# A change to a kernel

A Trainium2 kernel in raw Bass. Each change is traced through the code before it is run; then its result is given, and at the end why.

## The inputs

From the reference program:

~~~python
D_MODEL = 2048
BATCH = 1
SEQ = 256
DEPTH = 1
DEC_BATCH = 8
DEC_SEQ = 1
PAST_LEN = 1024
PAGE_SIZE = 128
A_HEADS = 8
A_DH = 128
A_W = A_HEADS * A_DH
MOBA_BLOCK = 256
MOBA_TOPK = 3
MOBA_Q_CHUNK = 32
T5_BUCKETS = 32
T5_MAX_DIST = 128
R_HEADS = 4
R_DK = 256
R_DV = 256
R_KW = R_HEADS * R_DK
R_VW = R_HEADS * R_DV
RET_CHUNK = 128
RET_ROPE_BASE = 10000.0
M_HEADS = 4
M_DH = 256
M_W = M_HEADS * M_DH
N_MEM = 256
D_FF = 5632
EPS = 1e-6
NEG_INF = -1e30
IN_SECTIONS = (A_W, A_W, A_W, R_KW, R_KW, R_VW, R_VW, M_W)
SPLIT_POINTS = tuple(int(s) for s in np.cumsum(IN_SECTIONS)[:-1])
IN_COLS = int(sum(IN_SECTIONS))
kernel_name = "hybrid_moba_retention_memory_decoder_step"
_drawn_inputs = setup_inputs
def setup_inputs(seed: int = 0) -> dict:
    key = jax.random.key(seed)
    ks = iter(jax.random.split(key, 48))
    n_pages = PAST_LEN // PAGE_SIZE
    used = DEC_BATCH * n_pages
    n_pool = used + used // 4
    def nrm(shape, scale):
        return jax.random.normal(next(ks), shape, jnp.float32) * scale
    def gain(shape):
        return 1.0 + nrm(shape, 0.05)
    page_table = jax.random.permutation(next(ks), n_pool)[:used].reshape(DEC_BATCH, n_pages).astype(jnp.int32)
    return {
        "x_prompt": nrm((BATCH, SEQ, D_MODEL), 1.0),
        "x_sample": nrm((DEC_BATCH, DEC_SEQ, D_MODEL), 1.0),
        "mem_prompt": nrm((BATCH, N_MEM, D_MODEL), 1.0),
        "cache_k": nrm((DEPTH, n_pool, PAGE_SIZE, A_HEADS, A_DH), 1.0),
        "cache_v": nrm((DEPTH, n_pool, PAGE_SIZE, A_HEADS, A_DH), 1.0),
        "cache_mem_k": nrm((DEPTH, DEC_BATCH, N_MEM, M_HEADS, M_DH), 1.0),
        "cache_mem_v": nrm((DEPTH, DEC_BATCH, N_MEM, M_HEADS, M_DH), 1.0),
        "state_ret": nrm((DEPTH, DEC_BATCH, R_HEADS, R_DK, R_DV), 0.1),
        "page_table": page_table,
        "t5_table": nrm((T5_BUCKETS, A_HEADS), 0.5),
        "ffn1_norm": gain((DEPTH, D_MODEL)),
        "ffn1_w1": nrm((DEPTH, D_MODEL, D_FF), D_MODEL ** -0.5),
        "ffn1_w3": nrm((DEPTH, D_MODEL, D_FF), D_MODEL ** -0.5),
        "ffn1_w2": nrm((DEPTH, D_FF, D_MODEL), D_FF ** -0.5),
        "mix_norm": gain((DEPTH, D_MODEL)),
        "mem_norm": gain((DEPTH, D_MODEL)),
        "w_in": nrm((DEPTH, D_MODEL, IN_COLS), D_MODEL ** -0.5),
        "w_mem_kv": nrm((DEPTH, D_MODEL, 2 * M_W), D_MODEL ** -0.5),
        "w_gate": nrm((DEPTH, D_MODEL, 3 * D_MODEL), D_MODEL ** -0.5),
        "b_gate": nrm((DEPTH, 3 * D_MODEL), 0.1),
        "w_br_moba": nrm((DEPTH, A_W, D_MODEL), A_W ** -0.5),
        "w_br_ret": nrm((DEPTH, R_VW, D_MODEL), R_VW ** -0.5),
        "w_br_mem": nrm((DEPTH, M_W, D_MODEL), M_W ** -0.5),
        "w_out": nrm((DEPTH, D_MODEL, D_MODEL), D_MODEL ** -0.5),
        "ffn2_norm": gain((DEPTH, D_MODEL)),
        "ffn2_w1": nrm((DEPTH, D_MODEL, D_FF), D_MODEL ** -0.5),
        "ffn2_w3": nrm((DEPTH, D_MODEL, D_FF), D_MODEL ** -0.5),
        "ffn2_w2": nrm((DEPTH, D_FF, D_MODEL), D_FF ** -0.5),
        "final_norm": gain((D_MODEL,)),
    }
def setup_inputs(seed=0):
    import zlib
    import numpy as np
    out = dict(_drawn_inputs(seed))
    spreads = {}
    factors = {'b_gate': 4.43, 'ffn2_norm': 3.003}
    for name, (base, spread) in spreads.items():
        noise = np.random.default_rng([zlib.crc32(name.encode()), seed]).standard_normal(out[name].shape)
        drawn = base * np.exp(spread * noise) if base else spread * noise
        out[name] = jnp.asarray(drawn.astype(out[name].dtype))
    for name, factor in factors.items():
        out[name] = (out[name] * factor).astype(out[name].dtype)
    return out
~~~

## The kernel

This version passes the check below. Parts that the changes do not touch are left out, as marked.

~~~python
import numpy as np
import concourse.bass as bass
import concourse.mybir as mybir
F32 = mybir.dt.float32
F32R = mybir.dt.float32r
I32 = mybir.dt.int32
ALU = mybir.AluOpType
ACT = mybir.ActivationFunctionType
AX = mybir.AxisListType
P = 128
D_MODEL, SEQ, DEC, PAST, PAGE = 2048, 256, 8, 1024, 128
A_HEADS, A_DH, MOBA_BLOCK, MOBA_TOPK, T5_BUCKETS, T5_MAX_DIST = 8, 128, 256, 3, 32, 128
R_HEADS, R_DK, R_DV, ROPE_BASE = 4, 256, 256, 10000.0
M_HEADS, M_DH, N_MEM = 4, 256, 256
BR_W = 1024
D_FF, EPS, NEG_INF = 5632, 1e-6, -1e30
N = SEQ + DEC
KT = D_MODEL // P
BT = BR_W // P
UK, UC = 8, 256
NPAGES = PAST // PAGE
N_BLOCKS = PAST // MOBA_BLOCK
HID = 16
FFN_BLOCKS = [(0, 16), (16, 16), (32, 12)]
B_MEM = 0
# ... lines 26 to 32 stand in the diff
B_END = B_FFN2 + FFN_BODIES
C_QA, C_QR, C_QM = 0, 3 * BR_W, 7 * BR_W
# ... lines 35 to 64 left out
def build(nc, d, o, sem, PS, block):
    base = -(-nc.sbuf_base // 64) * 64
    def at(name, shape, offset, dt=F32):
        return nc.alloc_sbuf_tensor_at(name, [P, *shape], dt, offset=base + offset)
    ROWT = N * 4
    A_X = 0
    A_H = A_X + KT * ROWT
    A_HID = A_H + 2 * KT * ROWT
    A_RAW = A_HID + 2 * HID * ROWT
    A_SPLIT = A_RAW + 4 * UK * UC * 4
    A_EV = A_SPLIT + 4 * UK * UC * 4
    A_SMALL = A_EV + 8 * ROWT
    A_MID = A_SMALL + 1856
    xT = at("xT", [KT, N], A_X)
    hH = at("hH", [KT, N], A_H, F32R)
    hL = at("hL", [KT, N], A_H + KT * ROWT, F32R)
# ... lines 81 to 85 left out
    EV = at("EV", [8, N], A_EV)
    off = A_SMALL
    def small(name, shape, dt=F32):
# ... lines 89 to 96 left out
    ptab = small("ptab", [DEC * NPAGES], I32)
# ... lines 98 to 102 left out
    MX = small("MX", [2, 2, 2])
    G_FFN1, G_MIX, G_MEM, G_FFN2, G_FINAL, G_BIAS = 0, 16, 32, 48, 64, 80
# ... lines 105 to 113 left out
    T8 = BT * ROWT
    HB = A_HID + 2 * BT * ROWT
    orH = at("orH", [BT, N], A_HID, F32R)
    orL = at("orL", [BT, N], A_HID + T8, F32R)
# ... lines 118 to 131 left out
    orS2 = at("orS2", [BT, DEC], HB + 2 * ROWT + 64 + 4096 + 8192 + 256)
    state = [at("state0", [R_HEADS, 2, R_DV], A_MID + 3 * T8),
# ... lines 134 to 158 stand in the diff
    qmS = at("qmS", [BR_W], A_MID + T8 + 16384)
    kvM = at("kvM", [4, BR_W], A_MID + T8)
# ... lines 161 to 167 stand in the diff
    t5row = at("t5row", [2 * SEQ], A_EV + 5184)
    def dec_tiles(kind, where, pages, heads):
# ... lines 170 to 182 left out
    DA = dec_tiles("A", DEC_A, NPAGES, A_HEADS)
# ... lines 184 to 190 stand in the diff
    silu_ready, prod_ready, hid_hi = sem("silu_ready"), sem("prod_ready"), sem("hid_hi")
    sig_ready, merge_step = sem("sig_ready"), sem("merge_step")
    rot_step = sem("rot_step")
# ... lines 194 to 201 stand in the diff
    stored = sem("stored")
    kept = sem("kept")
    turned, turn_out = sem("turned"), sem("turn_out")
    att_ps, att_sb, o_ps, o_sq, ms_ps, ms_ev, r_done, kd_ready, s_ps, s_out = map(sem, (
# ... lines 206 to 210 left out
    s_scaled, s_new, s_read, s_back, os_out = sem("s_scaled"), sem("s_new"), sem("s_read"), [
        sem(f"s_back{p}") for p in range(2)], sem("os_out")
    a_s, a_p, a_max, a_exp, a_norm, a_pt, a_ptc, a_o, a_hi, a_lo = map(sem, (
        "a_s", "a_p", "a_max", "a_exp", "a_norm", "a_pt", "a_ptc", "a_o", "a_hi", "a_lo"))
    bias_in = [sem(f"bias_in{p}") for p in range(2)]
    t5_ps, t5_ready = sem("t5_ps"), sem("t5_ready")
    kv_full = [sem(f"kv_full{s}") for s in range(4)]
    kv_used = [sem(f"kv_used{s}") for s in range(4)]
    qb_in = [sem(f"qb_in{s}") for s in range(2)]
    kq_ready = sem("kq_ready")
    gate_ps, sum_ps, d_sb, d_exp, d_max, d_maxall, d_logit = map(sem, (
# ... lines 222 to 228 stand in the diff
        turns.append((name, srcs, rows, width, dest))
# ... lines 230 to 244 left out
    def turn_samples(name, src, dest):
        for g in range(2):
            turn(name, [(src[:, 4 * g + k, SEQ:N], k) for k in range(4)], DEC, P,
                 dest[g * 512:(g + 1) * 512])
# ... lines 249 to 252 left out
    class RowDest:
        def __init__(self, t, *ix):
            self.t, self.ix = t, ix
# ... lines 256 to 267 stand in the diff
    for tt in range(2):
# ... lines 269 to 276 left out
    def turns_until(name):
        return turns_of(name)[-1][0] + 1
    def pe_turns(pe, name):
        for q, (_, srcs, rows_out, width, _) in turns_of(name):
            if q >= 2:
                pe.wait_ge(turn_out, q - 1)
            for src, block in srcs:
                n = src.shape[0]
                last = nc.tensor.transpose(PS[0:rows_out, q % 2, block * width:(block + 1) * width],
                                           src, ident[0:n, 0:n])
            last.then_inc(turned, 1)
    def act_turns(act, name):
        for q, (_, srcs, rows_out, width, dest) in turns_of(name):
            act.wait_ge(turned, q + 1)
            nc.scalar.activation(dest, PS[0:rows_out, q % 2, 0:len(srcs) * width].rearrange(
                "p (a c) -> p a c", a=len(srcs)), ACT.Copy).then_inc(turn_out, 1)
    def wait_count(eng, s, n):
        if not (isinstance(n, int) and n <= 0):
            eng.wait_ge(s, n)
    def first_apart(eng, n, body):
        body(0)
        with eng.Fori(1, n) as i:
            body(i)
    def sp_unit(sp, B, c, u, src):
        if not (isinstance(B, int) and B == 0 and c == 0):
            sp.wait_ge(split_ready, 8 * B + 4 * c + u - 3)
        nk = src.shape[0] // P
        sp.dma_start(raw[:, u, 0:nk, :], src.rearrange("(k p) c -> p k c", p=P)).then_inc(raw_full[u], 16)
    def sp_wide(sp, B, W, col):
        for c in range(2):
            for u in range(4):
                sp_unit(sp, B, c, u, W[(u % 2) * UK * P:(u % 2 + 1) * UK * P,
                                       bass.ds(col + 512 * c + UC * (u // 2), UC)])
    def sp_ffn(sp, B0, w1, w3, w2):
        B = B0
        for t0, n in FFN_BLOCKS:
# ... lines 313 to 319 left out
            nk = n // 2
            with sp.Fori(0, 2) as i:
                for c in range(2):
                    for u in range(4):
                        k0 = t0 + (u % 2) * nk
# ... lines 325 to 342 stand in the diff
            act.wait_ge(unit_used, 8 * B + 4 * c + u - 1)
        nc.scalar.activation(splitH[:, u % 2, 0:nk, :], raw[:, u, 0:nk, :], ACT.Copy).then_inc(hi_ready, 1)
    def dve_split(dve, B, c, u, nk=UK):
# ... lines 346 to 348 left out
    def split_body(split, eng, B, evac, nks=(8, 8, 8, 8), last=False):
        for c in range(2):
            split(eng, B, c, 2, nks[2])
            split(eng, B, c, 3, nks[3])
            if not (last and c == 1):
                nB, n_c = (B, 1) if c == 0 else (B + 1, 0)
                split(eng, nB, n_c, 0)
                split(eng, nB, n_c, 1)
            evac(B, c)
    def pe_unit(pe, B, c, u, rhs, tiles, n, start, stop):
        H, L = rhs
# ... lines 360 to 372 left out
    def pe_drained(pe, B):
        pe.wait_ge(set_free[0], B)
        pe.wait_ge(set_free[1], B)
    def pe_wide(pe, B, rhs, n=N, nk=UK):
        for c in range(2):
            pe_step_free(pe, B, c)
            for u in range(4):
                pe_unit(pe, B, c, u, rhs, range((u % 2) * nk, (u % 2 + 1) * nk), n, u % 2 == 0, u % 2 == 1)
    def pe_ffn(pe, B0):
        B = B0
        for _, n in FFN_BLOCKS:
# ... lines 384 to 387 left out
            pe_drained(pe, B)
# ... lines 389 to 405 stand in the diff
        def evac(B, c):
# ... lines 407 to 435 left out
        B, ups = B0, which * FFN_UPS
        on_act = split is act_split
        for blk, (_, n) in enumerate(FFN_BLOCKS):
# ... lines 439 to 454 left out
        src, n, _ = norm_args(name)
# ... lines 456 to 464 left out
        _, n, _ = norm_args(name)
# ... lines 466 to 476 left out
    def dve_norm(dve, link, name, out=None):
        src, n, g = norm_args(name)
# ... lines 479 to 632 left out
    class Kind:
        def __init__(self, name, heads, dt, et, causal, qT, kT, vtok, oH, oL, scale, q0):
            self.name, self.heads, self.dt, self.et, self.causal = name, heads, dt, et, causal
            self.qT, self.kT, self.vtok, self.oH, self.oL, self.scale = qT, kT, vtok, oH, oL, scale
# ... lines 637 to 644 stand in the diff
            if q >= 2:
                pe.wait_ge(a_p, q - 1)
# ... lines 647 to 755 left out
    class Decode:
        def __init__(self, name, pages, heads, kv, qB, t, qscr, base, scale, oT, oL):
            self.name, self.pages, self.heads, self.kv, self.qB, self.t = name, pages, heads, kv, qB, t
# ... lines 759 to 773 stand in the diff
                    n = p * K.pages + g
# ... lines 775 to 801 stand in the diff
                    ).then_inc(kv_used[s], 1)
    def dve_softmax(dve, link, K):
        t = K.t
        w = DEC * K.heads
        S, L = t["S"], t["L"]
# ... lines 807 to 811 left out
                nc.vector.tensor_copy(t["gate"][:, :, n, :], g2[:, :, n, 0, :])
            link(nc.vector.tensor_copy(t["excl"][:, :, 0, :], g2[:, :, 0, 1, :]))
            for n in range(N_BLOCKS):
                last = nc.vector.tensor_tensor(t["gate"][:, :, n, :], t["gate"][:, :, n, :], g2[:, :, n, 1, :], ALU.add)
# ... lines 816 to 823 left out
                    link(nc.vector.tensor_tensor(dst, t["gate"][:, :, m, :], t["gate"][:, :, n, :],
                                                 ALU.is_ge if m < n else ALU.is_gt))
# ... lines 826 to 865 left out
    def act_softmax(act, K):
        act.wait_ge(d_logit, K.q + 1)
        last = nc.scalar.activation(K.t["L"][:, :, :, :], K.t["L"][:, :, :, :], ACT.Exp)
        if K.name == "A":
            last = nc.scalar.activation(K.t["eo"][:, :, :], K.t["om"][:, :, :], ACT.Exp)
        last.then_inc(d_exp, 1)
    def pool_softmax(pool, K):
        pool.wait_ge(d_max, K.q + 1)
        nc.gpsimd.partition_all_reduce(K.t["mx"][:, :, :].rearrange("p b h -> p (b h)"),
                                       K.t["mp"][:, :, :].rearrange("p b h -> p (b h)"), P,
                                       bass.bass_isa.ReduceOp.max).then_inc(d_maxall, 1)
# ... lines 877 to 884 stand in the diff
                             K.t["S"][:, :, :, :].rearrange("p b g h -> p (b g h)"), start=True, stop=True
# ... lines 886 to 889 left out
    def pe_values(pe, K):
# ... lines 891 to 906 left out
    def dve_values(dve, K):
        s = (2 * K.pages - 1) % 4
        with dve.Fori(0, DEC // 2) as i:
            for p in range(2):
                n = K.base + DEC * K.pages + (p + 1) * K.pages - 1
# ... lines 912 to 920 stand in the diff
            link(nc.vector.tensor_tensor(t["o2"][:, :, :], vaS[:, :, :], t["eo"][:, :, :].rearrange("p b h -> p h b"),
# ... lines 922 to 928 stand in the diff
            d4 = dst[:, 4 * c:4 * c + 4, :]
            n = d4.shape[-1]
            nc.scalar.activation(d4, PS[:, 4 * c:4 * c + 4, 0:n], ACT.Copy).then_inc(set_free[c], 1)
        return evac
# ... lines 933 to 938 left out
    def rotate_evac(dve, link, dst, scale):
        def evac(B, c):
# ... lines 941 to 943 left out
            for h in range(2):
# ... lines 945 to 953 left out
                if h == 0:
# ... lines 955 to 1007 stand in the diff
            first_apart(eng, 4, body)
# ... lines 1009 to 1017 left out
    def _(sp):
# ... lines 1019 to 1023 left out
        sp.dma_start(xtok[:, :, :], d["x_prompt"].rearrange("(t p) c -> p t c", p=P)).then_inc(x_in, 16)
        sp.dma_start(stok[0:DEC, :], d["x_sample"]).then_inc(x_in, 16)
        sp_wide(sp, 0, d["w_mem_kv"], 0)
        sp_wide(sp, 1, d["w_mem_kv"], BR_W)
# ... lines 1028 to 1036 stand in the diff
        sp_ffn(sp, B_FFN2, d["ffn2_w1"], d["ffn2_w3"], d["ffn2_w2"])
        y0 = turns_of("y")[0][0]
        sp.wait_ge(turn_out, y0 + 8)
# ... lines 1040 to 1044 left out
    def _(pool):
# ... lines 1046 to 1050 left out
        pool.dma_start(o["mem_v_prompt"].rearrange("(t p) c -> p t c", p=P), mvTok0[:, :, :]).then_inc(stored, 16)
        pool.dma_start(scratch["mv"].rearrange("(t p) c -> p t c", p=P), mvTok0[:, :, :]).then_inc(kept, 16)
# ... lines 1053 to 1059 stand in the diff
        pool.dma_start(decay[:, :, :], d["decay"]).then_inc(decay_in, 16)
        pool.wait_ge(turn_out, turns_until("r"))
        pool.dma_start(scratch["vr"], vrS[0:DEC, :]).then_inc(kept, 16)
# ... lines 1063 to 1070 left out
        pool_states(pool)
# ... lines 1072 to 1084 stand in the diff
        pool.dma_start(o["k_sample"], rows[0:DEC, 0, :]).then_inc(stored, 16)
        pool.dma_start(o["v_sample"], rows[0:DEC, 1, :]).then_inc(stored, 16)
# ... lines 1087 to 1113 stand in the diff
        pe.wait_ge(gain_in, 96)
# ... lines 1115 to 1131 left out
        pe_drained(pe, B_IN)
        pe_norm(pe, "mix")
        pe.wait_ge(norm_done, 3)
        with pe.Fori(0, 4) as i:
            pe_wide(pe, i + B_IN_R, (hH, hL))
        pe_drained(pe, B_IN_A)
        pe_turns(pe, "r")
        pe.wait_ge(turn_out, turns_until("r"))
        pe_retention(pe)
        pe.wait_ge(s_out, R_HEADS)
        pe_states(pe)
        pe.wait_ge(samp_sq, 1)
        for et in range(2):
            last = nc.tensor.matmul(PS[:, 5, 0:R_HEADS * DEC], ones[:, :],
# ... lines 1146 to 1154 stand in the diff
            nc.tensor.matmul(PS[:, 2, A_HEADS * g:A_HEADS * (g + 1)], bkd[0:T5_BUCKETS, g * P:(g + 1) * P],
                             t5w[0:T5_BUCKETS, :], start=True, stop=True)
        nc.tensor.matmul(PS[:, 2, 64:64 + A_HEADS], ones[0:1, :], t5w[0:1, :],
# ... lines 1158 to 1183 stand in the diff
        pe_norm(pe, "ffn2")
# ... lines 1185 to 1191 left out
    def _(act):
# ... lines 1193 to 1214 left out
        act.wait_ge(kept, 48)
        act_retention(act)
        act_states(act)
# ... lines 1218 to 1238 stand in the diff
        act.wait_ge(set_free[1], B_FFN2)
# ... lines 1240 to 1246 left out
    def _(dve):
        link = Link(dve, dve_link)
# ... lines 1249 to 1284 left out
        link(nc.vector.tensor_tensor(orS2[:, :, :], orS2[:, :, :], grT[:, :, SEQ:N], ALU.mult))
# ... lines 1286 to 1323 stand in the diff
        dve.wait_ge(set_free[1], B_FFN2)
# ... lines 1325 to 1361 left out
        PS = ctx.enter_context(nc.psum_tensor("PS", [P, 8, 512], F32))
# ... lines 1363 to 1366 left out
~~~

## The check

Each version is built for the chip and then run in the instruction-level simulator with its race detector on. The run must end, and the outputs must be finite and agree with the reference within bounds. A version can fail by a data race, a semaphore race, a deadlock, NaN or inf, wrong values, a read of memory that it has not written, or a refusal by the build. The simulator fills memory that was never written with NaN and refuses most reads of bytes that still belong to an earlier tile.

## Change 1, to the kernel above

~~~diff
--- before.py
+++ after.py
@@ -26,7 +26,7 @@
 B_FFN1 = B_MEM + 2
 FFN_BODIES = sum(n // 4 + 2 for _, n in FFN_BLOCKS)
 B_IN = B_FFN1 + FFN_BODIES
-B_IN_R, B_IN_A, B_IN_M = B_IN, B_IN + 4, B_IN + 7
+B_IN_R, B_IN_M, B_IN_A = B_IN, B_IN + 4, B_IN + 5
 B_GATE = B_IN + 8
 B_OUT = B_GATE + 12
 B_FFN2 = B_OUT + 2
@@ -134,25 +134,25 @@
              at("state1", [R_HEADS, 2, R_DV], A_MID + 4 * T8 + 8192)]
     sqb = at("sqb", [2, 2, SEQ], A_EV)
     attb = at("attb", [2, 2, SEQ], A_EV + 4096)
-    oaH = at("oaH", [BT, N], HB, F32R)
-    oaL = at("oaL", [BT, N], HB + T8, F32R)
+    oaH = at("oaH", [BT, N], A_MID + 34816, F32R)
+    oaL = at("oaL", [BT, N], A_MID + 34816 + T8, F32R)
     qaT = at("qaT", [BT, N], A_MID)
     kaT = at("kaT", [BT, N], A_MID + T8)
     vaT = at("vaT", [BT, N], A_MID + 2 * T8)
     vaTok = at("vaTok", [2, BR_W], A_MID + 3 * T8)
-    rows = at("rows", [3, BR_W], A_MID + 3 * T8 + 8192)
+    rows = at("rows", [3, BR_W], A_X)
     kaTok = at("kaTok", [2, BR_W], A_EV)
-    bias = at("bias", [2, 2, SEQ], A_MID + 3 * T8 + 8192 + 12288)
-    AD = A_MID + 16384
+    bias = at("bias", [2, 2, SEQ], A_X + 12288)
+    vaS = at("vaS", [BT, DEC], A_MID + 4 * T8)
+    own = at("own", [BT, DEC], A_MID + 4 * T8 + 256)
+    biasD = at("biasD", [NPAGES, A_HEADS], A_MID + 4 * T8 + 512)
     kvA = at("kvA", [4, BR_W], A_MID)
-    qBA = at("qBA", [2, BR_W], AD)
-    SMALL_D = A_MID + 3 * T8 + 8192 + 12288
-    vaS = at("vaS", [BT, DEC], SMALL_D + 4096)
-    own = at("own", [BT, DEC], SMALL_D + 4352)
-    biasD = at("biasD", [NPAGES, A_HEADS], SMALL_D + 4608)
-    DEC_A = A_MID + 3 * T8
-    omH = at("omH", [BT, N], A_MID + 2 * KT * ROWT, F32R)
-    omL = at("omL", [BT, N], A_MID + 2 * KT * ROWT + T8, F32R)
+    qBA = at("qBA", [2, BR_W], A_MID + 16384)
+    DEC_A = A_MID + 24576
+    Sb = at("Sb", [2, NPAGES, A_HEADS], A_EV + 4 * ROWT)
+    accT = at("accT", [KT, N], A_X)
+    omH = at("omH", [BT, N], HB, F32R)
+    omL = at("omL", [BT, N], HB + T8, F32R)
     qmT = at("qmT", [BT, N], A_MID)
     mkT = at("mkT", [BT, N_MEM], A_MID + T8)
     mvTok = at("mvTok", [2, BR_W], A_MID + T8 + 8192)
@@ -161,7 +161,7 @@
     qBM = at("qBM", [2, BR_W], A_MID)
     mgH = at("mgH", [KT, N], A_MID, F32R)
     mgL = at("mgL", [KT, N], A_MID + KT * ROWT, F32R)
-    assert A_MID + 3 * KT * ROWT <= nc.sbuf_usable_end - base
+    assert A_MID + 34816 + 2 * T8 <= nc.sbuf_usable_end - base
     t5w = at("t5w", [A_HEADS], A_EV)
     bkp = at("bkp", [SEQ], A_EV + 64)
     bkd = at("bkd", [PAST], A_EV + 1088)
@@ -184,7 +184,7 @@
     DM = dec_tiles("M", A_EV, 2, M_HEADS)
     scratch = {n: nc.dram_tensor(f"scratch_{n}", list(s), F32, kind="Internal").ap() for n, s in {
         "t5": (A_HEADS, P, 2 * SEQ), "qa": (DEC, BR_W), "vr": (DEC, BR_W), "qm": (DEC, BR_W),
-        "mkT": (P, BT * N_MEM), "mv": (N_MEM, BR_W)}.items()}
+        "mkT": (P, BT * N_MEM), "mv": (N_MEM, BR_W), "x": (P, KT * N)}.items()}
     raw_full = [sem(f"raw_full{u}") for u in range(4)]
     hi_ready, split_ready, unit_used = sem("hi_ready"), sem("split_ready"), sem("unit_used")
     set_free = [sem(f"set_free{c}") for c in range(2)]
@@ -194,8 +194,6 @@
     sq_ready, sq_used, ms_ready, sqrt_ready, norm_rows, norm_hi, norm_done = map(sem, (
         "sq_ready", "sq_used", "ms_ready", "sqrt_ready", "norm_rows", "norm_hi", "norm_done"))
     dve_link = sem("dve_link")
-    ms_in = sem("ms_in")
-    act_link = sem("act_link")
     x_in, mem_in, gain_in, ident_in, rot_in, decay_in, t5_in, pt_in = map(sem, (
         "x_in", "mem_in", "gain_in", "ident_in", "rot_in", "decay_in", "t5_in", "pt_in"))
     ones_set, mk_in = sem("ones_set"), sem("mk_in")
@@ -222,7 +220,8 @@
         "gate_ps", "sum_ps", "d_sb", "d_exp", "d_max", "d_maxall", "d_logit"))
     own_ready, r_all_done, samp_sq, samp_ms, samp_var, samp_sqrt, m_done, a_done = map(sem, (
         "own_ready", "r_all_done", "samp_sq", "samp_ms", "samp_var", "samp_sqrt", "m_done", "a_done"))
-    d_prob, d_o, d_os = sem("d_prob"), sem("d_o"), sem("d_os")
+    d_prob, d_os = sem("d_prob"), sem("d_os")
+    s_in_place, os_copied, x_kept, x_back = sem("s_in_place"), sem("os_copied"), sem("x_kept"), sem("x_back")
     y_sent = sem("y_sent")
     turns = []
     def turn(name, srcs, rows, width, dest):
@@ -256,12 +255,12 @@
         def __getitem__(self, cols):
             return self.t[(slice(0, DEC), *self.ix, cols)].rearrange("p (a c) -> p a c", a=4)
     turn_samples("r", vrT, RowDest(vrS))
+    turn_samples("m", qmT, RowDest(qmS))
     turn_tokens("a", vaT, vaTok)
     turn_tokens("a", kaT, kaTok)
     turn_samples("a", kaT, RowDest(rows, 0))
     turn_samples("a", vaT, RowDest(rows, 1))
     turn_samples("a", qaT, RowDest(rows, 2))
-    turn_samples("m", qmT, RowDest(qmS))
     ytok = at("ytok", [2, D_MODEL], A_MID)
     ystok = at("ystok", [D_MODEL], A_MID + 16384)
     yT = at("yT", [KT, N], A_HID)
@@ -325,18 +324,59 @@
                         sp_unit(sp, i + B, c, u, w2[k0 * P:(k0 + nk) * P,
                                                     bass.ds(i * 1024 + (512 * c + UC * (u // 2)), UC)])
             B += 2
+    BRANCHES = [("w_br_ret", 1, (orH, orL)), ("w_br_mem", 2, (omH, omL)), ("w_br_moba", 0, (oaH, oaL))]
+    def sp_gate_unit(sp, r, i, c, u):
+        name, section, _ = BRANCHES[r]
+        col = i * 2 * UC + UC * c
+        if u < 2:
+            src = d["w_gate"][u * UK * P:(u + 1) * UK * P, bass.ds(col + section * D_MODEL, UC)]
+        else:
+            src = d[name][(3 - u) * 4 * P:(4 - u) * 4 * P]
+            if u == 3 and c == 1:
+                src = src.rearrange("k (i c n) -> k i (c n)", c=2, n=UC)[:, bass.ds(i, 1), UC:]
+                src = src.rearrange("k i n -> k (i n)")
+            else:
+                src = src[:, bass.ds(col, UC)]
+        sp_unit(sp, i + (B_GATE + 4 * r), c, u, src)
+    def sp_page(sp, values, i, i4, c, g):
+        s = g % 4
+        n0 = DKA.base // 4 + values * DEC * NPAGES // 4
+        page = sp.value_load(ptab[0:1, bass.ds(i * 2 * NPAGES + (c * NPAGES + g), 1)],
+                             min_val=0, max_val=d["cache_k"].shape[0] - 1)
+        sp.wait_ge(kv_used[s], i4 + (n0 + 2 * c + g // 4))
+        sp.dma_start(kvA[:, s, :], d["cache_v" if values else "cache_k"][bass.ds(page, 1), :, :].rearrange(
+            "a p c -> (a p) c")).then_inc(kv_full[s], 16)
     def sp_gates(sp):
-        with sp.Fori(0, 4) as i:
-            for s in range(6):
-                b, c, br = s // 2, s % 2, s % 3
-                col = i * 512 + UC * (s // 3)
+        for u in range(4):
+            sp_gate_unit(sp, 0, 0, 0, u)
+        sp.wait_ge(kept, 96)
+        sp.wait_ge(a_lo, A_HEADS + M_HEADS)
+        for r in range(2):
+            def body(i):
+                i4 = i * 4 if isinstance(i, int) else sp.snap(i * 4)
+                for c in range(2):
+                    if r == 0:
+                        sp.wait_ge(kv_used[3], i4 + (DKA.base // 4 + 2 * c - 2))
+                        sp.dma_start(qBA[:, c, :], scratch["qa"][bass.ds(i * 2 + c, 1), :].to_broadcast(
+                            [P, BR_W])).then_inc(qb_in[c], 16)
+                    for u in range(4):
+                        if c == 0:
+                            sp_gate_unit(sp, r, i, 1, u)
+                        elif isinstance(i, int):
+                            sp_gate_unit(sp, r + 1, 0, 0, u)
+                        else:
+                            sp_gate_unit(sp, r, i + 1, 0, u)
+                        sp_page(sp, r, i, i4, c, 2 * u)
+                        sp_page(sp, r, i, i4, c, 2 * u + 1)
+            with sp.Fori(0, 3) as i:
+                body(i)
+            body(3)
+        for u in range(4):
+            sp_gate_unit(sp, 2, 0, 1, u)
+        with sp.Fori(1, 4) as i:
+            for c in range(2):
                 for u in range(4):
-                    if u < 2:
-                        src = d["w_gate"][u * UK * P:(u + 1) * UK * P, bass.ds(col + br * D_MODEL, UC)]
-                    else:
-                        src = d[("w_br_moba", "w_br_ret", "w_br_mem")[br]][
-                            (u - 2) * 4 * P:(u - 1) * 4 * P, bass.ds(col, UC)]
-                    sp_unit(sp, i * 3 + (B_GATE + b), c, u, src)
+                    sp_gate_unit(sp, 2, i, c, u)
     def act_split(act, B, c, u, nk=UK):
         act.wait_ge(raw_full[u], 32 * B + 16 * (c + 1))
         if not (isinstance(B, int) and B == 0 and c == 0 and u < 2):
@@ -389,17 +429,33 @@
             with pe.Fori(0, 2) as i:
                 pe_wide(pe, i + B, (hidH, hidL), nk=n // 2)
             B += 2
-    def pe_gates(pe):
+    def pe_gates(pe, r):
         with pe.Fori(0, 4) as i:
-            for s in range(6):
-                B, c = i * 3 + (B_GATE + s // 2), s % 2
+            for c in range(2):
+                B = i + (B_GATE + 4 * r)
                 pe_step_free(pe, B, c)
-                o_br = ((oaH, oaL), (orH, orL), (omH, omL))[s % 3]
                 for u in range(4):
                     if u < 2:
                         pe_unit(pe, B, c, u, (hH, hL), range(u * UK, (u + 1) * UK), N, u == 0, u == 1)
                     else:
-                        pe_unit(pe, B, c, u, o_br, range((u - 2) * 4, (u - 1) * 4), N, u == 2, u == 3)
+                        if r == 1 and u == 2:
+                            pe.wait_ge(os_copied, i * 2 + (c + 1))
+                        pe_unit(pe, B, c, u, BRANCHES[r][2], range((3 - u) * 4, (4 - u) * 4), N, u == 2, u == 3)
+                    if r == 1 and u:
+                        if u == 1:
+                            pe.wait_ge(set_free[1 - c], B + c)
+                        for g in ((), (0, 1), (2, 3), (4, 5, 6, 7))[u]:
+                            pe_page(pe, i, c, g)
+    def pe_page(pe, i, c, g):
+        s = g % 4
+        n0 = DKA.base // 4 + DEC * NPAGES // 4
+        pe.wait_ge(kv_full[s], i * 64 + 16 * (n0 + 2 * c + g // 4 + 1))
+        for h in range(A_HEADS):
+            last = nc.tensor.matmul(
+                PS[:, 4 * (1 - c) + 3, h:h + 1], kvA[:, s, h * P:(h + 1) * P],
+                DA["L"][:, bass.ds(i * 2 + c, 1), g, h:h + 1].rearrange("p a h -> p (a h)"),
+                start=g == 0 and h == 0, stop=g == NPAGES - 1, skip_group_check=True)
+        last.then_inc(kv_used[s], 1)
     def step_made(eng, B, c):
         eng.wait_ge(unit_used, 8 * B + 4 * c + 4)
     def ffn_evac_act(act, up0, B0, i):
@@ -637,8 +693,8 @@
             self.q0 = q0
         def keys(self, it):
             return P * (it + 1) if self.causal else SEQ
-    KA = Kind("A", A_HEADS, 1, 1, True, qaT, kaT, vaTok, oaH, oaL, A_DH ** -0.5, 0)
-    KM = Kind("M", M_HEADS, 2, 2, False, qmT, mkT, mvTok, omH, omL, M_DH ** -0.5, A_HEADS)
+    KA = Kind("A", A_HEADS, 1, 1, True, qaT, kaT, vaTok, oaH, oaL, A_DH ** -0.5, M_HEADS)
+    KM = Kind("M", M_HEADS, 2, 2, False, qmT, mkT, mvTok, omH, omL, M_DH ** -0.5, 0)
     def pe_attend(pe, K):
         def scores(h):
             q = K.q0 + h
@@ -759,15 +815,15 @@
             self.qscr, self.base, self.scale, self.oH, self.oL = qscr, base, scale, oT, oL
             self.dh = BR_W // heads
             self.et = self.dh // P
-            self.q = 0 if name == "A" else 1
-    DKA = Decode("A", NPAGES, A_HEADS, kvA, qBA, DA, "qa", 0, A_DH ** -0.5, oaH, oaL)
-    DKM = Decode("M", 2, M_HEADS, kvM, qBM, DM, "qm", 2 * DEC * NPAGES, M_DH ** -0.5, omH, omL)
+            self.q = 1 if name == "A" else 0
+    DKM = Decode("M", 2, M_HEADS, kvM, qBM, DM, "qm", 0, M_DH ** -0.5, omH, omL)
+    DKA = Decode("A", NPAGES, A_HEADS, kvA, qBA, DA, "qa", 2 * DEC * 2, A_DH ** -0.5, oaH, oaL)
     def pool_decode(pool, K, values):
         def body(i):
             for p in range(2):
                 b = i * 2 + p
                 if not values:
-                    wait_count(pool, kq_ready, i * 2 * K.pages + K.q * DEC * NPAGES)
+                    wait_count(pool, kq_ready, i * 2 * K.pages)
                     pool.dma_start(K.qB[:, p, :], scratch[K.qscr][bass.ds(b, 1), :].to_broadcast([P, BR_W])
                                    ).then_inc(qb_in[p], 16)
                 for g in range(K.pages):
@@ -775,27 +831,21 @@
                     at_n = K.base + values * DEC * K.pages + n
                     s = n % 4
                     wait_count(pool, kv_used[s], i * (2 * K.pages // 4) + at_n // 4)
-                    if K.name == "A":
-                        page = pool.value_load(ptab[0:1, bass.ds(i * 2 * K.pages + n, 1)],
-                                               min_val=0, max_val=d["cache_k"].shape[0] - 1)
-                        src = d["cache_v" if values else "cache_k"][bass.ds(page, 1), :, :].rearrange(
-                            "a p c -> (a p) c")
-                    else:
-                        src = d["cache_mem_v" if values else "cache_mem_k"][
-                            bass.ds(b, 1), g * P:(g + 1) * P, :].rearrange("a p c -> (a p) c")
+                    src = d["cache_mem_v" if values else "cache_mem_k"][
+                        bass.ds(b, 1), g * P:(g + 1) * P, :].rearrange("a p c -> (a p) c")
                     pool.dma_start(K.kv[:, s, :], src).then_inc(kv_full[s], 16)
         first_apart(pool, DEC // 2, body)
     def dve_scores(dve, K):
         with dve.Fori(0, DEC // 2) as i:
             for p in range(2):
-                dve.wait_ge(qb_in[p], i * 16 + 64 * K.q + 16)
+                dve.wait_ge(qb_in[p], i * 16 + 16)
                 for g in range(K.pages):
                     n = p * K.pages + g
                     s = n % 4
                     dve.wait_ge(kv_full[s], i * (16 * (2 * K.pages // 4)) + 16 * ((K.base + n) // 4 + 1))
                     last = nc.vector.tensor_tensor(K.kv[:, s, :], K.kv[:, s, :], K.qB[:, p, :], ALU.mult)
                     last.then_inc(kq_ready, 1)
-                    dve.wait_ge(kq_ready, i * 2 * K.pages + (K.q * DEC * NPAGES + n + 1))
+                    dve.wait_ge(kq_ready, i * 2 * K.pages + (n + 1))
                     nc.vector.tensor_reduce(
                         K.t["S"][:, bass.ds(i * 2 + p, 1), g, :].rearrange("p a h -> p (a h)"),
                         K.kv[:, s, :].rearrange("p (h c) -> p h c", h=K.heads), AX.X, ALU.add
@@ -877,8 +927,7 @@
     def pe_softmax(pe, K):
         w = DEC * K.heads
         if K.name == "A":
-            for s in range(4):
-                pe.wait_ge(kv_used[s], (K.base + DEC * K.pages) // 4)
+            pe.wait_ge(s_in_place, DEC)
             nc.tensor.matmul(PS[:, 1, 0:w], ones[:, :], own[:, :, :].rearrange("p h b -> p (h b)"),
                              start=True, stop=True)
             nc.tensor.matmul(PS[:, 0, 0:DEC * K.pages * K.heads], ones[:, :],
@@ -912,9 +961,8 @@
                 dve.wait_ge(kv_used[n % 4], i * (2 * K.pages // 4) + (n // 4 + 1))
                 nc.vector.tensor_copy(K.t["oS"][:, :, bass.ds(i * 2 + p, 1)],
                                       PS[:, 4 + p, 0:BT].rearrange("p (a c) -> p a c", c=1)).then_inc(d_os, 1)
-    def dve_decode_out(dve, link, K):
+    def dve_decode_out(dve, link, K, done):
         t = K.t
-        dve.wait_ge(d_os, 8 * K.q + 8)
         o_s = t["oS"][:, :, :]
         if K.name == "A":
             link(nc.vector.tensor_tensor(t["eo"][:, :, :], t["eo"][:, :, :], t["x1"][:, :, :], ALU.mult))
@@ -922,7 +970,8 @@
                                          ALU.mult))
             link(nc.vector.tensor_tensor(o_s, o_s, t["o2"][:, :, :], ALU.add))
         link(nc.vector.tensor_copy(K.oH[:, :, SEQ:N], o_s))
-        link(nc.vector.tensor_tensor(K.oL[:, :, SEQ:N], o_s, K.oH[:, :, SEQ:N].bitcast(F32), ALU.subtract))
+        nc.vector.tensor_tensor(K.oL[:, :, SEQ:N], o_s, K.oH[:, :, SEQ:N].bitcast(F32),
+                                ALU.subtract).then_inc(done, 1)
     def copy_evac(eng, dst, sc=True):
         def evac(B, c):
             step_made(eng, B, c)
@@ -955,53 +1004,73 @@
                     link(last)
             last.then_inc(set_free[c], 1)
         return evac
-    def gate_evac_act(act, i, s):
+    def gate_evac_act(act, i, r):
         def evac(B, c):
             step_made(act, B, c)
             for m in range(2):
-                g = bass.ds(i * 4 + (G_BIAS + KT * (s % 3) + 2 * (s // 3) + m), 1)
+                g = bass.ds(i * 4 + (G_BIAS + KT * BRANCHES[r][1] + 2 * c + m), 1)
                 last = nc.scalar.activation(EV[:, 2 * c + m, :], PS[:, 4 * c + m, 0:N], ACT.Sigmoid,
                                             bias=gT[:, g])
             last.then_inc(sig_ready, 1)
         return evac
-    def gate_evac_dve(dve, i, s):
-        MS = 4
+    def gate_evac_dve(dve, i, r):
         def evac(B, c):
-            br, p = s % 3, s // 3
-            dve.wait_ge(sig_ready, i * 6 + (s + 1))
-            if br == 0:
-                wait_count(dve, merge_step, i * 2 * MS + MS * p)
-                nc.vector.tensor_tensor(EV[:, 4:6, :], EV[:, 2 * c:2 * c + 2, :],
-                                        PS[:, 4 * c + 2:4 * c + 4, 0:N], ALU.mult).then_inc(set_free[c], 1)
+            acc = accT[:, bass.ds(i * 4 + 2 * c, 2), :]
+            gate, proj = EV[:, 2 * c:2 * c + 2, :], PS[:, 4 * c + 2:4 * c + 4, 0:N]
+            dve.wait_ge(sig_ready, i * 2 + (8 * r + c + 1))
+            if r == 0:
+                nc.vector.tensor_tensor(acc, gate, proj, ALU.mult).then_inc(set_free[c], 1)
                 return
-            n = lambda k: i * 2 * MS + (MS * p + k)
-            if br == 2:
-                dve.wait_ge(merge_step, n(1))
-            nc.vector.tensor_tensor(EV[:, 6:8, :], EV[:, 2 * c:2 * c + 2, :],
-                                    PS[:, 4 * c + 2:4 * c + 4, 0:N], ALU.mult).then_inc(set_free[c], 1)
+            done = i * 2 + c if r == 1 else i * 6 + (8 + 3 * c)
+            wait_count(dve, merge_step, done)
+            nc.vector.tensor_tensor(EV[:, 6:8, :], gate, proj, ALU.mult).then_inc(set_free[c], 1)
             dve.wait_ge(set_free[c], B + 1)
-            if br == 1:
-                dve.wait_ge(set_free[1 - c], B + c)
-            nc.vector.tensor_tensor(EV[:, 4:6, :], EV[:, 4:6, :], EV[:, 6:8, :], ALU.add).then_inc(merge_step, 1)
-            if br == 2:
-                hi = mgH[:, bass.ds(i * 4 + 2 * p, 2), :]
-                dve.wait_ge(merge_step, n(2))
-                nc.vector.tensor_copy(hi, EV[:, 4:6, :]).then_inc(merge_step, 1)
-                dve.wait_ge(merge_step, n(3))
-                nc.vector.tensor_tensor(mgL[:, bass.ds(i * 4 + 2 * p, 2), :], EV[:, 4:6, :],
+            nc.vector.tensor_tensor(acc, acc, EV[:, 6:8, :], ALU.add).then_inc(merge_step, 1)
+            if r == 2:
+                hi = mgH[:, bass.ds(i * 4 + 2 * c, 2), :]
+                dve.wait_ge(merge_step, done + 1)
+                nc.vector.tensor_copy(hi, acc).then_inc(merge_step, 1)
+                dve.wait_ge(merge_step, done + 2)
+                nc.vector.tensor_tensor(mgL[:, bass.ds(i * 4 + 2 * c, 2), :], acc,
                                         hi.bitcast(F32), ALU.subtract).then_inc(merge_step, 1)
         return evac
-    def split_gates(split, eng):
+    def dve_page(dve, i, c, g):
+        s = g % 4
+        n0 = DKA.base // 4
+        if g == 0:
+            dve.wait_ge(qb_in[c], i * 16 + 16 * (DEC // 2 + 1))
+            wait_count(dve, s_in_place, i * 2 + (c - 1))
+        dve.wait_ge(kv_full[s], i * 64 + 16 * (n0 + 2 * c + g // 4 + 1))
+        for h in range(A_HEADS):
+            k = kvA[:, s, h * P:(h + 1) * P]
+            last = nc.vector.tensor_tensor_reduce(k, k, qBA[:, c, h * P:(h + 1) * P], 1.0, 0.0,
+                                                  ALU.mult, ALU.add, Sb[:, c, g, h:h + 1])
+        last.then_inc(kv_used[s], 1)
+        if g == NPAGES - 1:
+            dve.wait_ge(kv_used[s], i * 4 + (n0 + 2 * c + 2))
+            nc.vector.tensor_copy(DA["S"][:, bass.ds(i * 2 + c, 1), :, :], Sb[:, c:c + 1, :, :]
+                                  ).then_inc(s_in_place, 1)
+    def dve_sample_out(dve, i, c):
+        n0 = DKA.base // 4 + DEC * NPAGES // 4
+        dve.wait_ge(kv_used[3], i * 4 + (n0 + 2 * c + 2))
+        nc.vector.tensor_copy(DA["oS"][:, :, bass.ds(i * 2 + c, 1)],
+                              PS[:, 4 * (1 - c) + 3, 0:BT].rearrange("p (a c) -> p a c", c=1)
+                              ).then_inc(os_copied, 1)
+    def split_gates(split, eng, r):
+        on_act = split is act_split
         def body(i):
-            for s in range(6):
-                B, c = i * 3 + (B_GATE + s // 2), s % 2
-                split(eng, B, c, 2, 4)
-                split(eng, B, c, 3, 4)
+            B = i + (B_GATE + 4 * r)
+            for c in range(2):
                 nB, n_c = (B, 1) if c == 0 else (B + 1, 0)
-                split(eng, nB, n_c, 0)
-                split(eng, nB, n_c, 1)
-                (gate_evac_act if split is act_split else gate_evac_dve)(eng, i, s)(B, c)
-        if split is act_split:
+                for j, (b, cc, u, nk) in enumerate(((B, c, 2, 4), (B, c, 3, 4), (nB, n_c, 0, UK), (nB, n_c, 1, UK))):
+                    split(eng, b, cc, u, nk)
+                    if not on_act and r == 0:
+                        dve_page(eng, i, c, 2 * j)
+                        dve_page(eng, i, c, 2 * j + 1)
+                (gate_evac_act if on_act else gate_evac_dve)(eng, i, r)(B, c)
+                if not on_act and r == 1:
+                    dve_sample_out(eng, i, c)
+        if on_act or r == 2:
             with eng.Fori(0, 4) as i:
                 body(i)
         else:
@@ -1028,9 +1097,10 @@
         sp_ffn(sp, B_FFN1, d["ffn1_w1"], d["ffn1_w3"], d["ffn1_w2"])
         with sp.Fori(0, 4) as i:
             sp_wide(sp, i + B_IN_R, d["w_in"], i * BR_W + C_QR)
+        sp_wide(sp, B_IN_M, d["w_in"], C_QM)
         with sp.Fori(0, 3) as i:
             sp_wide(sp, i + B_IN_A, d["w_in"], i * BR_W + C_QA)
-        sp_wide(sp, B_IN_M, d["w_in"], C_QM)
+        sp.wait_ge(pt_in, 16)
         sp_gates(sp)
         with sp.Fori(0, 2) as i:
             sp_wide(sp, i + B_OUT, d["w_out"], i * BR_W)
@@ -1053,7 +1123,9 @@
         pool.dma_start(scratch["mkT"], mkT0[:, :, :].rearrange("p a c -> p (a c)")).then_inc(kept, 16)
         pool.wait_ge(kept, 32)
         pool.wait_ge(stored, 32)
-        pool.wait_ge(unit_used, 8 * B_IN)
+        pool.wait_ge(set_free[0], B_IN)
+        pool.wait_ge(set_free[1], B_IN)
+        pool.dma_start(scratch["x"], xT[:, :, :].rearrange("p a c -> p (a c)")).then_inc(x_kept, 16)
         pool.dma_start(cosT[:, :], d["cos"]).then_inc(rot_in, 16)
         pool.dma_start(sinT[:, :], d["sin"]).then_inc(rot_in, 16)
         pool.dma_start(kdecay[:, :, :], d["kdecay"]).then_inc(decay_in, 16)
@@ -1072,13 +1144,23 @@
         pool.wait_ge(s_back[0], 64)
         pool.wait_ge(s_back[1], 64)
         pool.wait_ge(r_all_done, 1)
+        pool.dma_start(mkT[:, :, :].rearrange("p a c -> p (a c)"), scratch["mkT"]).then_inc(mk_in, 16)
+        pool.dma_start(mvTok[:, :, :], scratch["mv"].rearrange("(t p) c -> p t c", p=P)).then_inc(mk_in, 16)
+        pool.wait_ge(turn_out, turns_until("m"))
+        pool.dma_start(scratch["qm"], qmS[0:DEC, :]).then_inc(kept, 16)
+        pool.wait_ge(kept, 64)
+        pool.wait_ge(a_lo, M_HEADS)
+        pool_decode(pool, DKM, 0)
+        pool_softmax(pool, DKM)
+        pool_decode(pool, DKM, 1)
+        pool.wait_ge(m_done, 1)
         pool.dma_start(t5w[0:T5_BUCKETS, :], d["t5_table"]).then_inc(t5_in, 16)
         pool.dma_start(bkp[0:T5_BUCKETS, :], d["bucket_prompt"]).then_inc(t5_in, 16)
         pool.dma_start(bkd[0:T5_BUCKETS, :], d["bucket_decode"]).then_inc(t5_in, 16)
         pool.wait_ge(t5_ready, 1)
         pool.dma_start(scratch["t5"], t5row[0:A_HEADS, :].unsqueeze(1).to_broadcast([A_HEADS, P, 2 * SEQ])
                        ).then_inc(kept, 16)
-        pool.wait_ge(kept, 64)
+        pool.wait_ge(kept, 80)
         pool.wait_ge(turn_out, turns_until("a"))
         pool.dma_start(o["v_prompt"].rearrange("(t p) c -> p t c", p=P), vaTok[:, :, :]).then_inc(stored, 16)
         pool.dma_start(o["k_prompt"].rearrange("(t p) c -> p t c", p=P), kaTok[:, :, :]).then_inc(stored, 16)
@@ -1087,27 +1169,17 @@
         pool.dma_start(scratch["qa"], rows[0:DEC, 2, :]).then_inc(kept, 16)
         for h in range(A_HEADS):
             if h >= 2:
-                pool.wait_ge(a_p, h - 1)
+                pool.wait_ge(a_p, M_HEADS + h - 1)
             for it in range(2):
                 diag = bass.AP(tensor=scratch["t5"].tensor, offset=h * P * 2 * SEQ + SEQ - 1 - it * P,
                                ap=[[2 * SEQ - 1, P], [1, SEQ]])
                 pool.dma_start(bias[:, h % 2, it, :], diag).then_inc(bias_in[h % 2], 16)
-        pool.wait_ge(kept, 80)
+        pool.wait_ge(kept, 96)
         pool.wait_ge(stored, 96)
-        pool.wait_ge(a_lo, A_HEADS)
-        pool_decode(pool, DKA, 0)
         pool_softmax(pool, DKA)
-        pool_decode(pool, DKA, 1)
-        pool.wait_ge(a_done, 1)
-        pool.dma_start(mkT[:, :, :].rearrange("p a c -> p (a c)"), scratch["mkT"]).then_inc(mk_in, 16)
-        pool.dma_start(mvTok[:, :, :], scratch["mv"].rearrange("(t p) c -> p t c", p=P)).then_inc(mk_in, 16)
-        pool.wait_ge(turn_out, turns_until("m"))
-        pool.dma_start(scratch["qm"], qmS[0:DEC, :]).then_inc(kept, 16)
-        pool.wait_ge(kept, 96)
-        pool.wait_ge(a_lo, A_HEADS + M_HEADS)
-        pool_decode(pool, DKM, 0)
-        pool_softmax(pool, DKM)
-        pool_decode(pool, DKM, 1)
+        pool.wait_ge(merge_step, 8 + 3 * 8)
+        pool.dma_start(xT[:, :, :].rearrange("p a c -> p (a c)"), scratch["x"]).then_inc(x_back, 16)
+        pool.wait_ge(x_back, 16)
     @block.tensor
     def _(pe):
         pe.wait_ge(ident_in, 16)
@@ -1146,9 +1218,19 @@
                                     orS2[:, et:BT:2, :], start=et == 0, stop=et == 1)
         last.then_inc(samp_ms, 1)
         pe.wait_ge(r_all_done, 1)
+        pe_wide(pe, B_IN_M, (hH, hL))
+        pe_drained(pe, B_IN_A)
+        pe_turns(pe, "m")
+        pe.wait_ge(turn_out, turns_until("m"))
+        pe.wait_ge(mk_in, 32)
+        pe_attend(pe, KM)
+        pe.wait_ge(a_lo, M_HEADS)
+        pe_softmax(pe, DKM)
+        pe_values(pe, DKM)
+        pe.wait_ge(m_done, 1)
         with pe.Fori(0, 3) as i:
             pe_wide(pe, i + B_IN_A, (hH, hL))
-        pe_drained(pe, B_IN_M)
+        pe_drained(pe, B_GATE)
         pe.wait_ge(t5_in, 48)
         nc.tensor.matmul(PS[0:A_HEADS, 3, 0:SEQ], t5w[0:T5_BUCKETS, :], bkp[0:T5_BUCKETS, :], start=True, stop=True)
         for g in range(NPAGES):
@@ -1158,26 +1240,18 @@
                          start=True, stop=True).then_inc(t5_ps, 1)
         pe_turns(pe, "a")
         pe.wait_ge(turn_out, turns_until("a"))
-        pe.wait_ge(t5_ready, 2)
+        pe.wait_ge(own_ready, 1)
         pe_attend(pe, KA)
-        pe.wait_ge(own_ready, 1)
-        pe.wait_ge(a_lo, A_HEADS)
+        pe.wait_ge(a_lo, M_HEADS + A_HEADS)
+        pe_gates(pe, 0)
+        pe_drained(pe, B_GATE + 4)
         pe_softmax(pe, DKA)
-        pe_values(pe, DKA)
+        pe.wait_ge(d_prob, 2)
+        pe_gates(pe, 1)
         pe.wait_ge(a_done, 1)
-        pe_wide(pe, B_IN_M, (hH, hL))
-        pe_drained(pe, B_GATE)
-        pe_turns(pe, "m")
-        pe.wait_ge(turn_out, turns_until("m"))
-        pe.wait_ge(mk_in, 32)
-        pe_attend(pe, KM)
-        pe.wait_ge(a_lo, A_HEADS + M_HEADS)
-        pe_softmax(pe, DKM)
-        pe_values(pe, DKM)
-        pe.wait_ge(m_done, 1)
-        pe_gates(pe)
+        pe_gates(pe, 2)
         pe_drained(pe, B_OUT)
-        pe.wait_ge(merge_step, 4 * KT // 2)
+        pe.wait_ge(merge_step, 8 + 3 * 8)
         with pe.Fori(0, 2) as i:
             pe_wide(pe, i + B_OUT, (mgH, mgL))
         pe_drained(pe, B_FFN2)
@@ -1218,21 +1292,24 @@
         act.wait_ge(samp_var, 1)
         nc.scalar.activation(rt[:, 0:R_HEADS * DEC], rs[:, 0:R_HEADS * DEC], ACT.Sqrt).then_inc(samp_sqrt, 1)
         act.wait_ge(r_all_done, 1)
-        split_body(act_split, act, B_IN_A, copy_evac(act, qaT))
-        split_body(act_split, act, B_IN_A + 1, copy_evac(act, kaT))
-        split_body(act_split, act, B_IN_A + 2, copy_evac(act, vaT))
-        act.wait_ge(s_back[0], 64)
-        act.wait_ge(s_back[1], 64)
-        act.wait_ge(kept, 64)
-        act_turns(act, "a")
-        act_attend(act, KA)
-        act_softmax(act, DKA)
-        act.wait_ge(a_done, 1)
         split_body(act_split, act, B_IN_M, copy_evac(act, qmT))
         act_turns(act, "m")
         act_attend(act, KM)
         act_softmax(act, DKM)
-        split_gates(act_split, act)
+        act.wait_ge(m_done, 1)
+        act.wait_ge(s_back[0], 64)
+        act.wait_ge(s_back[1], 64)
+        split_body(act_split, act, B_IN_A, copy_evac(act, qaT))
+        split_body(act_split, act, B_IN_A + 1, copy_evac(act, kaT))
+        split_body(act_split, act, B_IN_A + 2, copy_evac(act, vaT))
+        act.wait_ge(kept, 80)
+        act.wait_ge(x_kept, 16)
+        act_turns(act, "a")
+        act_attend(act, KA)
+        split_gates(act_split, act, 0)
+        act_softmax(act, DKA)
+        split_gates(act_split, act, 1)
+        split_gates(act_split, act, 2)
         with act.Fori(0, 2) as i:
             split_body(act_split, act, i + B_OUT, none)
         act.wait_ge(set_free[0], B_FFN2)
@@ -1286,38 +1363,38 @@
         link(nc.vector.tensor_copy(orH[:, :, SEQ:N], orS2[:, :, :]))
         nc.vector.tensor_tensor(orL[:, :, SEQ:N], orS2[:, :, :], orH[:, :, SEQ:N].bitcast(F32),
                                 ALU.subtract).then_inc(r_all_done, 1)
+        split_body(dve_split, dve, B_IN_M, none)
+        dve_attend(dve, link, KM)
+        dve_scores(dve, DKM)
+        for s in range(4):
+            dve.wait_ge(kv_used[s], DEC * 2 // 4)
+        dve_softmax(dve, link, DKM)
+        dve_values(dve, DKM)
+        dve.wait_ge(d_os, DEC)
+        dve_decode_out(dve, link, DKM, m_done)
         for k in range(3):
             split_body(dve_split, dve, B_IN_A + k, none)
         dve.wait_ge(t5_ps, 1)
         nc.vector.memset(t5row[0:A_HEADS, SEQ:2 * SEQ], NEG_INF)
         nc.vector.tensor_copy(biasD[:, :, :].rearrange("p g h -> p (g h)"), PS[:, 2, 0:64])
         nc.vector.tensor_copy(bias0[:, :], PS[:, 2, 64:64 + A_HEADS])
-        link(nc.vector.tensor_copy(t5row[0:A_HEADS, 0:SEQ], PS[0:A_HEADS, 3, 0:SEQ]))
-        nc.vector.tensor_copy(vaS[:, :, :], vaT[:, :, SEQ:N]).then_inc(t5_ready, 1)
+        nc.vector.tensor_copy(t5row[0:A_HEADS, 0:SEQ], PS[0:A_HEADS, 3, 0:SEQ]).then_inc(t5_ready, 1)
+        nc.vector.tensor_copy(vaS[:, :, :], vaT[:, :, SEQ:N])
         nc.vector.tensor_tensor(own[:, :, :], qaT[:, :, SEQ:N], kaT[:, :, SEQ:N], ALU.mult).then_inc(own_ready, 1)
-        dve.wait_ge(own_ready, 1)
-        nc.vector.tensor_copy(MX[:, 0, 0, :], own[:, 0, 0:2]).then_inc(t5_ready, 1)
-        dve.wait_ge(kept, 80)
+        dve.wait_ge(kept, 96)
         dve.wait_ge(stored, 96)
         dve_attend(dve, link, KA)
-        dve.wait_ge(kept, 80)
-        dve_scores(dve, DKA)
-        for s in range(4):
-            dve.wait_ge(kv_used[s], DEC * NPAGES // 4)
+        dve.wait_ge(x_kept, 16)
+        split_gates(dve_split, dve, 0)
+        dve.wait_ge(s_in_place, DEC)
         dve_softmax(dve, link, DKA)
-        dve_values(dve, DKA)
-        dve_decode_out(dve, link, DKA)
-        nc.vector.tensor_copy(MX[:, 0, 0, :], own[:, 0, 0:2]).then_inc(a_done, 1)
-        split_body(dve_split, dve, B_IN_M, none)
-        dve_attend(dve, link, KM)
-        dve_scores(dve, DKM)
-        for s in range(4):
-            dve.wait_ge(kv_used[s], (DKM.base + DEC * 2) // 4)
-        dve_softmax(dve, link, DKM)
-        dve_values(dve, DKM)
-        dve_decode_out(dve, link, DKM)
-        nc.vector.tensor_copy(MX[:, 0, 0, :], DM["oS"][:, 0, 0:2]).then_inc(m_done, 1)
-        split_gates(dve_split, dve)
+        nc.vector.memset(DA["oS"][:, :, :], 0.0).then_inc(os_copied, 1)
+        dve.wait_ge(os_copied, 1)
+        split_gates(dve_split, dve, 1)
+        dve.wait_ge(os_copied, DEC + 1)
+        dve_decode_out(dve, link, DKA, a_done)
+        split_gates(dve_split, dve, 2)
+        dve.wait_ge(x_back, 16)
         with dve.Fori(0, 2) as i:
             split_body(dve_split, dve, i + B_OUT, add_evac_dve(dve, i, 1.0))
         dve.wait_ge(set_free[0], B_FFN2)
~~~

### Trace

1. Hunks in order.
- `B_IN_M` and `B_IN_A` swap: M is body `B_IN+4`, A is `B_IN+5..7`.
- Layout: `oaH/oaL` to `A_MID+34816`, `omH/omL` to `HB`, `rows` and `bias` into `A_X`, `vaS/own/biasD` to `A_MID+4*T8`, `DEC_A` to `A_MID+24576`. New `Sb` and `accT`; the assert limit changes.
- `scratch["x"]`; `ms_in`, `act_link`, `d_o` dropped; `s_in_place`, `os_copied`, `x_kept`, `x_back` added.
- Turn "m" moves ahead of turn "a".
- `sp_gates`, `pe_gates`, `pe_page`, `sp_page`, `dve_page`, `dve_sample_out`, `split_gates`: branch-major gates with the paged decode woven in.
- `Kind`/`Decode`: M is first; `DKA.base` = 32.
- Queues: attention M and decode M run before projection A on pool, pe, act and dve. The act waits on `s_back` move behind the M part.

2. Byte map. `ROWT` = 1056, `T8` = 8448, `A_HID` = 50688, `A_RAW` = 84480, `A_EV` = 150016, `A_MID` = 160320. Top of `oaL` is 160320+34816+16896 = 212032. The usable room is about 212,800 bytes, so about 800 bytes stay. The exact base and end are in no printed line; growth over the passing 211008 is 1024 bytes. `rows` is 12288 and `bias` 4096, total 16384 of `A_X`'s 16896: fits. `omL` ends at 67584+16896 = 84480 = `A_RAW`: fits. `Sb` lies at `A_EV`+4224..4736, below `EV[:, 6:8]` at 6336: fits. `DEC_A` has 33792-24576 = 9216 bytes before `vaS`; the sizes in `dec_tiles` are left out, so that total stays open.

3. Is `xT` overwritten before it is saved? The pool queue issues the store of `scratch["x"]` after `set_free[0]` and `set_free[1]` reach `B_IN`, so FFN1's additions are in. ACT's turns "a", the first writer of `rows`, follow `act.wait_ge(x_kept, 16)`. Pool writes `bias` only after `turn_out` of "a". DVE writes `accT` after `x_kept`, `kept` 96 and `stored` 96. The reload follows `merge_step` 32, and DVE waits `x_back` before adding. `merge_step` totals 8 for r=1 plus 8*3 for r=2 = 32. Closed.

4. The paged keys. M makes 32 loads, 8 per slot, so `n0` = 8. Step (0,0), g=0: SP waits `kv_used[0]` >= 8 and DVE waits `kv_full[0]` >= 16*9. Step (1,1), g=5: SP waits `kv_used[1]` >= 4+8+2+1 = 15, DVE waits 64+16*12 = 256, that is 16 loads. Last, (3,1), g=7: SP waits 12+8+2+1 = 23, DVE waits 192+192 = 384, that is 24 loads. Values start at `n0` = 24. These agree. `qBA[c]` reload waits `kv_used[3]` >= 4i+8+2c-2, which covers the step two earlier. The first load over `qaT` waits `a_lo` 12; the `own` and `vaS` reads precede `own_ready`, which PE takes before attention. The counts close.

5. Banks for the values. At c=0 the gates use banks 0..3 and `pe_page` uses bank 7; at c=1 it uses bank 3. Before its first page PE waits `set_free[1-c]` >= `B+c`, so the previous step's bank 7 or 3 has been evacuated. Could the next projection overwrite the page sums? At u == 2 PE waits `os_copied` >= 2i+c+1. The memset gives 1 and sample (i,c) raises it to 2i+c+2, so (0,1) waits 2, sample (0,0). The first middle trip (1,0) waits 3, and (3,1) waits 8. `start` only at g=0, h=0 clears the bank's bits and the other seven columns then overwrite, as the Trainium skill's PSUM page describes. Closed.

6. Can SP starve the gates? Units for the next step are issued beside this step's pages. Pages 4, 5 of a step need pages 0, 1 used, at PE's u == 2, whose raw units were loaded one step before. Pages 0, 1 need the previous step's 4, 5, at its u == 3, also already loaded. DVE's r == 0 interleave takes pages 0..7 in the same order as SP. No cycle is found.

7. Now the early M phase against the retention state. ACT previously ran `act.wait_ge(s_back[0], 64)` and `[1]` before `act_turns(act, "a")`, the first ACT write over `state0`. In the new order ACT waits only `r_all_done`, evacuates `qmT`, runs `act_turns(act, "m")`, and reaches the two `s_back` waits after `m_done`. Does turn "m" touch a state tile? `qmS = at("qmS", [BR_W], A_MID + T8 + 16384)` covers `A_MID`+24832..28928. `state0` starts at `A_MID + 3 * T8` = +25344 and holds 4*2*256*4 = 8192 bytes, to +33536. The overlap is 25344..28928, 3584 bytes on partitions 0..7. `qmT` itself at +0..8448 does not touch either state.

8. Is the write ordered after the DMA that carries `state0` back by some other route? Turn "m" writes after `turned`. PE reaches `pe_turns(pe, "m")` after `r_all_done`, `pe_wide(B_IN_M)` and `pe_drained(B_IN_A)`. Its `mk_in` wait, which would inherit pool's `s_back` waits, stands after the turns. SP's M weight loads wait only on splits, and DVE goes straight from `r_all_done` to its splits. `r_all_done` is the increment on DVE's `orL` sample write; the bodies before it are partly left out, including those of the state loop. In the printed lines only pool waits for the final 64 before this point. Reuse waits for earlier samples cannot cover the last write-back of `state0`. A DMA is known to be over once its completion semaphore has its full count, according to the Trainium skill's DMA page.

9. Might the other M buffers collide too? `mkT` and `mvTok` at +8448..24832 are loaded by pool after its `s_back` waits. `kvM` reuses them after `a_lo` 4, and `qBM` overlays `qmT` after the same wait. `DM` and then `t5w` at `A_EV` are separated by `m_done`, whose increment sits on the last decode operation. `kaTok` follows `kept` 80. `kept` runs mv, mkT, vr = 48, qm 64, t5 80, qa 96: consistent. Only `qmS` is exposed.

10. Weighing. Gate counts, banks and the round trip of x close. Open on space are `dec_tiles` in 9216 bytes and the assert's end. The fault met first is ACT's copy into `qmS` against the outgoing DMA of `state0`, ordered by no printed line since the `s_back` waits were placed after it. In time the DMA may well be finished by then, so values might be right, but a detector that follows ordering would report the pair. The forecast is a data race, with a remaining doubt that an omitted retention line waits on `s_back`.

Verdict before the run: it fails with a data race (chance of passing: 25 in 100).

### Result

The version deadlocked.

~~~text
DeadlockException: Deadlock detected!
simulate(): machine quiescent with 15 timeline(s) still parked — deadlock:
  Core 0: PE waits for ACT, ACT waits for PE.
  The program has branches, so an instruction said to be still to come may never run.
  Core 0: PE is stuck at I-6817 (EventSemaphore, just before kernel.py:284): set_free0 (Sem107
~~~

## Why change 1 failed

Another version passed the same check. Against the failing version (the hunks that bear on the fault; 7 others are left out):

~~~diff
--- before.py
+++ after.py
@@ -1206,7 +1208,7 @@
         pe.wait_ge(norm_done, 3)
         with pe.Fori(0, 4) as i:
             pe_wide(pe, i + B_IN_R, (hH, hL))
-        pe_drained(pe, B_IN_A)
+        pe_drained(pe, B_IN_M)
         pe_turns(pe, "r")
         pe.wait_ge(turn_out, turns_until("r"))
         pe_retention(pe)
~~~

`pe_drained(pe, B)` waits for both `set_free` semaphores to reach `B`, so its argument must equal the number of bodies already issued. The four retention bodies are followed by the unchanged lines `pe_drained(pe, B_IN_A)` and `pe_turns(pe, "r")`. `FFN_BODIES` is 6+6+5 = 17, so `B_IN` is 2+17 = 19. After bodies 19 to 22, `set_free[0]` ends at 23.

Change 1 makes `B_IN_M` 23 and `B_IN_A` 24, so PE waits for 24. Only the M body can supply that increment, and PE issues it later in the same queue, in `pe_wide(pe, B_IN_M, (hH, hL))` after `r_all_done`. Before the change `B_IN_A` was 23, which protected the line.

The message names PE stopped on `set_free0`, with ACT waiting for PE. ACT's wait is not named; likely it is `turned` in `act_turns`.

The repair turns the argument into `B_IN_M`, 23 again. This cures the fault: the drain once more waits for exactly the four bodies. The rule comes from the code, and the message confirms it. A chip would hang too, since the debugging page of the Trainium skill lists an unsatisfiable semaphore wait as a cause of hangs (not run).

The trace in hindsight. Step 1 noted that `B_IN_M` and `B_IN_A` swap, but no step visited the unchanged users of those names. The printed `pe_drained(pe, B_IN_A)` before `pe_turns(pe, "r")` shows the wait one body too high. Step 8 quoted only the later `pe_drained(B_IN_A)`, which is right because the M body precedes it, and assumed PE gets that far.

The race of steps 7, 8 and 10 was not shown. The bytes overlap as computed, but the missing order was inferred from printed lines while the state loop is left out. The printed hunk of the passing version touches neither the overlap of `qmS` with `state0` nor the late `s_back` waits, but seven hunks are left out, so whether that version keeps them, and whether any line orders the pair, is not visible.

Step 6 also misplaces a page. In `((), (0, 1), (2, 3), (4, 5, 6, 7))[u]`, PE uses pages 0 and 1 at `u == 1`, not `u == 2`. Its finding of no cycle covers the gate loop alone. The counts of steps 4 and 5 recompute correctly.

To carry over. When a change reorders numbered bodies by redefining their base constants, recompute every unchanged wait that uses those constants. Compare each with the number of bodies that its own queue has issued by then.
